# A change to a kernel

A Trainium2 kernel in Tile. Each change is traced through the code before it is run; then its result is given, and at the end why.

## The inputs

From the reference program:

~~~python
D_MODEL = 1024
BATCH = 1
SEQ = 1024
DEPTH = 1
DEC_BATCH = 1
DEC_SEQ = 64
PAST_LEN = 256
CHUNK = 64
N_SB_HEADS = 8
SB_HEAD_DIM = D_MODEL // N_SB_HEADS
D_SB = N_SB_HEADS * SB_HEAD_DIM
SB_BLOCK = 128
N_SG_GROUPS = 4
D_SG = D_MODEL
SG_GROUP_DIM = D_SG // N_SG_GROUPS
SG_CHUNK = 128
N_MEM = 256
N_MEM_HEADS = 4
MEM_HEAD_DIM = D_MODEL // N_MEM_HEADS
D_MEMQ = N_MEM_HEADS * MEM_HEAD_DIM
N_BRANCH = 3
D_FF = -(-8 * D_MODEL // (3 * 256)) * 256
IN_SIZES = (D_SB, D_SB, D_SB, D_SG, D_SG, D_MEMQ)
D_IN = sum(IN_SIZES) + N_BRANCH * D_MODEL
EPS = 1e-6
kernel_name = "stickbreak_gmlp_memory_stream_encoder"
_first_inputs = setup_inputs
_narrow_inputs = setup_inputs
~~~

The reference program's inputs, by name, type and shape:

~~~text
x_prompt: float32 [1, 1024, 1024]
x_sample: float32 [1, 64, 1024]
cache_sb_k: float32 [1, 1, 256, 8, 128]
cache_sb_v: float32 [1, 1, 256, 8, 128]
cache_mem_k: float32 [1, 1, 256, 4, 256]
cache_mem_v: float32 [1, 1, 256, 4, 256]
mem_prompt: float32 [1, 256, 1024]
g_pre_mix: float32 [1, 1024]
w_in: float32 [1, 1024, 9216]
b_gate: float32 [1, 3072]
ln_sg_g: float32 [1, 1024]
ln_sg_b: float32 [1, 1024]
w_spatial: float32 [1, 4, 128, 128]
b_spatial: float32 [1, 4, 128]
g_mem: float32 [1, 1024]
w_mem_kv: float32 [1, 1024, 2048]
w_branch: float32 [1, 3, 1024, 1024]
w_out: float32 [1, 1024, 1024]
g_post_mix: float32 [1, 1024]
g_pre_ffn: float32 [1, 1024]
w_ffn_in: float32 [1, 1024, 5632]
w_ffn_out: float32 [1, 2816, 1024]
g_post_ffn: float32 [1, 1024]
~~~

## The kernel

This version passes the check below. Parts that the changes do not touch are left out, as marked.

~~~python
import math
from contextlib import ExitStack
import concourse.bass as bass
import concourse.tile as tile
from concourse import mybir
from concourse.masks import make_identity
from concourse._compat import with_exitstack
F32 = mybir.dt.float32
F32R = mybir.dt.float32r
AF = mybir.ActivationFunctionType
ALU = mybir.AluOpType
AX = mybir.AxisListType
P = 128
T = 1088
HT = 544
D = 1024
D_FF = 2816
EPS = 1e-6
NSLOT = 40
NSMALL = 11
SUBS = {"a": (0, 256), "b": (256, 288)}
FGROUPS = [6, 6, 5, 5]
SB_LAG = 3
OT = 24
SG_STEP = 6
N_SPLIT = 3
@with_exitstack
def encoder_layer(
    ctx: ExitStack,
    tc: tile.TileContext,
    x_prompt, x_sample, cache_sb_k, cache_sb_v, cache_mem_k, cache_mem_v, mem_prompt,
    g_pre_mix, w_in, b_gate, ln_sg_g, ln_sg_b, w_spatial, b_spatial, g_mem, w_mem_kv,
    w_branch, w_out, g_post_mix, g_pre_ffn, w_ffn_in, w_ffn_out, g_post_ffn,
    y_prompt, y_sample, sb_k_prompt, sb_v_prompt, mem_k_prompt, mem_v_prompt,
    sb_k_sample, sb_v_sample, sg_v_sample,
):
    nc = tc.nc
    ctx.enter_context(tc.manual_schedule())
    keep = ctx.enter_context(tc.tile_pool(name="keep", bufs=1))
    sm = ctx.enter_context(tc.tile_pool(name="sm", bufs=4))
    arena = ctx.enter_context(tc.tile_pool(name="arena", bufs=1))
    ps = ctx.enter_context(tc.tile_pool(name="ps", bufs=2, space=bass.MemoryType.PSUM))
    dram = ctx.enter_context(tc.tile_pool(name="dram", bufs=1, space=bass.MemoryType.DRAM))
    cnt = [0]
    def nm(s):
        cnt[0] += 1
        return f"{s}_{cnt[0]}"
    def A(shape, dt=F32, s="a"):
        return arena.tile(shape, dt, tag="s", name=nm(s), bufs=NSLOT)
    def U(shape, dt=F32, s="u"):
        return arena.tile(shape, dt, tag="u", name=nm(s), bufs=NSMALL)
    def PB():
        return ps.tile([P, 1024], F32, tag="b", name=nm("pb"), bufs=3)
    def PT():
        return ps.tile([P, 512], F32, tag="t", name=nm("pt"), bufs=2)
    def dtile(shape, s):
        return dram.tile(shape, F32, tag=s, name=s)
    def f32(ap):
        return ap.bitcast(F32)
    def f32r(ap):
        return ap.bitcast(F32R)
    def load(dst, src):
        nc.sync.dma_start(dst, src)
    def store(dst, src):
        nc.sync.dma_start(dst, src)
    def act(out, in_, f=AF.Copy, **kw):
        nc.scalar.activation(out, in_, f, **kw)
    def sub(out, a, b):
        nc.vector.tensor_tensor(out, a, b, op=ALU.subtract)
    def add(out, a, b):
        nc.vector.tensor_tensor(out, a, b, op=ALU.add)
    def mul(out, a, b):
        nc.vector.tensor_tensor(out, a, b, op=ALU.mult)
    def split(src, hi, lo):
        act(hi, src)
        sub(lo, src, f32(hi))
    def mm3(out, wh, wl, xh, xl, start, stop):
        nc.tensor.matmul(out, lhsT=wh, rhs=xh, start=start, stop=False)
        nc.tensor.matmul(out, lhsT=wh, rhs=xl, start=False, stop=False)
        nc.tensor.matmul(out, lhsT=wl, rhs=xh, start=False, stop=stop)
    def tp(out, in_):
        nc.tensor.transpose(out, in_, ident)
    ident = keep.tile([P, P], F32, tag="ident", name="ident")
    make_identity(nc, ident)
    mhalf = keep.tile([P, 1], F32, tag="mhalf", name="mhalf")
    nc.vector.memset(mhalf, -0.5)
    cols = keep.tile([P, 64], F32, tag="cols", name="cols")
    zero = keep.tile([P, P], F32, tag="zero", name="zero")
    nc.gpsimd.memset(zero, 0.0)
    c_gmem, c_gpre, c_gffn, c_lng, c_lnb = [cols[:, 8 * i:8 * i + 8] for i in range(5)]
    c_gate = cols[:, 40:64]
    memk = [dtile([P, 1024], f"memk{h}") for h in range(4)]
    memv = [dtile([P, 1024], f"memv{h}") for h in range(4)]
    mqT = [[dtile([P, T], f"mqT{r}{p}") for p in "hl"] for r in range(8)]
    qT = [[dtile([P, T], f"qT{r}{p}") for p in "hl"] for r in range(8)]
    kT = [[dtile([P, T], f"kT{r}{p}") for p in "hl"] for r in range(8)]
    vS = [[dtile([P, 1024], f"vS{r}{p}") for p in "hl"] for r in range(8)]
    v8S = [dtile([64, P], f"v8S{r}") for r in range(8)]
    uT = [dtile([P, T], f"uT{r}") for r in range(8)]
    vgS = dtile([9, P, D], "vgS")
    gsc = [dtile([P, T], f"gsc{r}") for r in range(24)]
    osc = [dtile([8, P, T], f"osc{i}") for i in range(3)]
    x2sc = [dtile([P, D], f"x2sc{t}") for t in range(9)]
    actS = [dtile([P, T], f"actS{f}") for f in range(22)]
    now = [0]
    due = []
    bg = []
    def later(n, fn):
        due.append((now[0] + n, fn))
    def tick(n=1):
        now[0] += 1
        i = 0
        while i < len(due):
            if due[i][0] <= now[0]:
                due.pop(i)[1]()
            else:
                i += 1
        while n > 0 and bg:
            try:
                next(bg[0])
                n -= 1
            except StopIteration:
                bg.pop(0)
    def drain():
        while bg or due:
            tick()
    raws, wops, steps = [], [], []
    raw_t, wop_t = {}, {}
    nraw, nwop = [0], [0]
    RA = [2]
    LA = [2]
    def get_raw(i):
        while nraw[0] <= min(i + RA[0], len(raws) - 1):
            raw_t[nraw[0]] = raws[nraw[0]]()
            nraw[0] += 1
        return raw_t[i]
    def get_wop(i):
        while nwop[0] <= min(i + LA[0], len(wops) - 1):
            wop_t[nwop[0]] = wops[nwop[0]]()
            nwop[0] += 1
        return wop_t[i]
    pos = [0]
    def run(n, bgn=1):
        for _ in range(n):
            ws, fn = steps[pos[0]]
            pos[0] += 1
            tiles = [get_wop(w) for w in ws]
            fn(tiles)
            for w in ws:
                wop_t.pop(w, None)
            tick(bgn)
    def raw_load(srcs, nk):
        def f():
            r = A([P, nk, 256], F32, "raw")
            w = 256 // len(srcs)
            for i, s in enumerate(srcs):
                load(r[:, :, i * w:(i + 1) * w], s.rearrange("(k p) m -> p k m", p=P))
            return r
        raws.append(f)
        return len(raws) - 1
    def wsplit(src, nk=4):
        t = A([P, 2, nk, P], F32R, "whl")
        split(src, t[:, 0], t[:, 1])
        return t
    X = {}
    def x_alloc(name, s):
        n = SUBS[s][1]
        X[name, s] = (A([P, 4, n], F32R, f"Xh{name}{s}"), A([P, 4, n], F32R, f"Xl{name}{s}"))
    PCOL = {"a": (256, 512), "b": (512, 800), "ab": (256, 800)}
    TCOL = {"a": (0, 256), "b": (256, 544), "ab": (0, 544)}
    def strassen_unit(halves, subs, consume):
        r0 = raw_load(halves[0], 4)
        r1 = raw_load(halves[1], 4)
        st = {}
        lo_, hi_ = TCOL[subs]
        pl, ph = PCOL[subs]
        def blk(i):
            r = get_raw(r0 if i in ("11", "21") else r1)
            return r[:, :, :P] if i[0] == "1" else r[:, :, P:]
# ... lines 180 to 197 left out
        def product(w, xname, post):
            wi = mk(w)
            def f(tiles):
                wt = tiles[0]
                pt = PB()
                for s in subs:
                    c0, c1 = PCOL[s]
                    xh, xl = X[xname, s]
                    for k in range(4):
                        mm3(pt[:, c0:c1], wt[:, 0, k, :], wt[:, 1, k, :], xh[:, k, :], xl[:, k, :], k == 0, k == 3)
                post(pt[:, pl:ph])
            steps.append(([wi], f))
        def C(m, t):
            c = st["c"][m]
            return c[:, t * HT:(t + 1) * HT] if subs == "ab" else c[:, t, :]
        def u():
            return U([P, HT])[:, lo_:hi_]
        def p1(pt):
            st["t1"] = u()
            act(st["t1"], pt)
        def p2(pt):
            if subs == "ab":
                st["c"] = [A([P, T], F32, "c") for _ in range(2)]
            else:
                st["c"] = [(U if subs == "a" else A)([P, 2, hi_ - lo_], F32, "c") for _ in range(2)]
            add(C(0, 0), pt, st["t1"])
        def p6(pt):
            st["U2"] = u()
            add(st["U2"], pt, st["t1"])
        def p7(pt):
            st["U3"] = u()
            add(st["U3"], pt, st["U2"])
        def p5(pt):
            add(C(1, 1), pt, st["U3"])
            st["U4"] = u()
            add(st["U4"], pt, st["U2"])
        def p3(pt):
            add(C(0, 1), pt, st["U4"])
        def p4(pt):
            add(C(1, 0), pt, st["U3"])
            consume(subs, st["c"])
        product("A11", "B11", p1)
# ... lines 240 to 245 left out
    CHUNKS = [(0, "a"), (0, "b"), (1, "a"), (1, "b")]
    def xchunk(k, t, s):
        xh, xl = X[f"B{k // 4 + 1}{t + 1}", s]
        return xh[:, k % 4, :], xl[:, k % 4, :]
    def conv_pair(parts, xf, halves, evac, post=None):
        rs = [raw_load(srcs, nk) for srcs, nk in parts]
        def mk(i, m):
            nk = parts[i][1]
            def f():
                return wsplit(get_raw(rs[i])[:, :, m * P:(m + 1) * P], nk)
            wops.append(f)
            return len(wops) - 1
        for m in range(2):
            ws = [mk(i, m) for i in range(len(parts))]
            K = sum(nk for _, nk in parts)
            def f(tiles, m=m, K=K):
                for hi, chunks in enumerate(halves):
                    pt = PB()
                    for (t, s, out) in chunks:
                        k = 0
                        for i, (_, nk) in enumerate(parts):
                            for kk in range(nk):
                                xh, xl = xf(k, t, s)
                                mm3(out(pt), tiles[i][:, 0, kk, :], tiles[i][:, 1, kk, :], xh, xl,
                                    k == 0, k == K - 1)
                                k += 1
                    evac(m, hi, pt)
                    if post:
                        post(m, hi)
                    if hi < len(halves) - 1:
                        tick()
            steps.append((ws, f))
    def cols_of(a, b):
        return lambda pt: pt[:, a:b]
    HALVES = [[(t, "a", cols_of(256, 512)), (t, "b", cols_of(512, 800))] for t in range(2)]
    def tile_rows(i):
        if i < 8:
            return [((i % 2) * HT + (i // 2) * P, P)]
        return [(512, 32), (HT + 512, 32)]
    def segs(i, prompt, sample):
        r = 0
        for t0, n in tile_rows(i):
            a = t0
            while a < t0 + n:
                e = min(t0 + n, 1024) if a < 1024 else t0 + n
                src = prompt[a:e, :] if a < 1024 else sample[a - 1024:e - 1024, :]
                yield src, r, e - a
                r += e - a
                a = e
    def nrows(i):
        return P if i < 8 else 64
    def load_tile(i, prompt, sample, s="xt"):
        t = A([P, D], F32, s)
        if i == 8:
            nc.gpsimd.memset(t[64:, :], 0.0)
        for src, r, n in segs(i, prompt, sample):
            load(t[r:r + n, :], src)
        return t
    def pipeline(seqs):
        n = max(a + len(st) for a, st in seqs)
        for t in range(n):
            for a, st in seqs:
                if 0 <= t - a < len(st):
                    st[t - a]()
            yield
    def rstd_of(ss, n):
        r = sm.tile([P, 1], F32, tag="rstd", name=nm("rstd"))
        nc.vector.tensor_scalar(r, ss, 1.0 / n, EPS, op0=ALU.mult, op1=ALU.add)
        nc.gpsimd.tensor_tensor(r, r, mhalf, op=ALU.pow)
        return r
    def rms_stages(x, out, dve=True):
        d = {}
        def sq():
            ss = sm.tile([P, 1], F32, tag="ss1", name=nm("ss1"))
            xx, oo = x(), out()
            act(A([P, D], F32, "junk") if oo is xx else oo, xx, AF.Square, accum_out=ss)
            d["r"] = rstd_of(ss, D)
        def sc():
            nc.vector.tensor_scalar(out(), x(), d["r"], None, op0=ALU.mult)
        return [sq, sc]
    def tr8(src):
        pt = PB().rearrange("p (k q) -> p k q", k=8)
        for k in range(8):
            tp(pt[:, k, :], src[:, k * P:(k + 1) * P])
        return pt
    def psub(out, a, b):
        nc.gpsimd.tensor_tensor(out, a, b, op=ALU.subtract)
    def form_stages(j, get, gcol):
        s = "a" if j < 2 else "b"
        c = (j % 2) * P if j < 4 else 256
        n = P if j < 4 else 32
        d = {}
        g = gcol.unsqueeze(2).to_broadcast([P, 8, n])
        def put(name, src):
            hi, lo = X[name, s]
            split(src, hi[:, :, c:c + n], lo[:, :, c:c + n])
        def f0():
            if s not in XA:
                XA.add(s)
                for n_ in XN:
                    x_alloc(n_, s)
            b0 = d["b0"] = (A if n == P else U)([P, 8, n], F32, "bt0")
            if j < 4:
                mul(b0, tr8(get(2 * j)), g)
            else:
                p = tr8(get(8))
                b1 = d["b1"] = U([P, 8, n], F32, "bt1")
                mul(b0, p[:, :, :32], g)
                mul(b1, p[:, :, 32:64], g)
        def f1():
            if j < 4:
                b1 = d["b1"] = A([P, 8, n], F32, "bt1")
                mul(b1, tr8(get(2 * j + 1)), g)
            put("B11", d["b0"][:, :4])
        def f2():
            b0, b1 = d["b0"], d["b1"]
            d["v"] = b0[:, :4], b0[:, 4:], b1[:, :4], b1[:, 4:]
            b11, b21, b12, b22 = d["v"]
            psub(b11, b12, b11)
            put("B21", b21)
            put("B22", b22)
        def f3():
            b11, b21, b12, b22 = d["v"]
            psub(b12, b22, b12)
            sub(b22, b22, b11)
            put("T1", b11)
        def f4():
            b11, b21, b12, b22 = d["v"]
            put("T3", b12)
            sub(b21, b21, b22)
            put("T2", b22)
        def f5():
            put("T4", d["v"][1])
        return [f0, f1, f2, f3, f4, f5]
    XA = set()
    XN = ["B11", "B21", "T2", "T3", "T1", "B22", "T4"]
    MH = {}
    def memkv_pair(h, kv):
        col = kv * D + h * 256
        parts = [([w_mem_kv[0, kh * 512:(kh + 1) * 512, col:col + 256]], 4) for kh in range(2)]
        st = {}
        def evac(m, hi, pt):
            if m == 0:
                st["t"] = U([P, 2, 256], F32, "mkT")
            act(st["t"][:, m, :], pt[:, :256])
            if m == 1:
                later(1, fin)
        def fin():
            t = st["t"]
            pt = PT().rearrange("p (m d) -> p m d", m=2)
            for m in range(2):
                for dt in range(2):
# ... lines 398 to 403 left out
            def put():
                store(dst[0, 0, :, h, :].rearrange("(m p) d -> p m d", p=P), o)
                store((memv if kv else memk)[h], f32(hl).rearrange("p s m d -> p (s m d)"))
# ... lines 407 to 413 left out
    def win_halves(col):
        return [[w_in[0, kh * 512:(kh + 1) * 512, col:col + 256]] for kh in range(2)]
    def rows_out(dst, f=None):
        def g(p):
            def consume(subs, c):
                for m in range(2):
                    if f is not None:
                        act(c[m], c[m], f)
                def put():
                    for m in range(2):
                        store(dst[2 * p + m], c[m])
                later(2, put)
            return consume
        return g
    def split_out(dst, c):
        hi = A([P, T], F32R, "rowh")
        act(hi, c)
        sub(c, c, f32(hi))
        def put():
            store(dst[0], f32(hi))
            store(dst[1], c)
        later(2, put)
    def q_out(dst):
        def g(p):
            def consume(subs, c):
                for m in range(2):
                    later(m, lambda m=m: split_out(dst[2 * p + m], c[m]))
            return consume
        return g
    def gates_out(p):
        def consume(subs, c):
            for m in range(2):
                r = 2 * p + m
                act(c[m], c[m], AF.Sigmoid, bias=c_gate[:, r:r + 1])
            def put():
                for m in range(2):
                    store(gsc[2 * p + m], c[m])
            later(2, put)
        return consume
# ... lines 453 to 455 left out
            def g():
                pt = PT()
                blocks = [0, 1, 2, 3] if q == 0 else [4, 5, 6, 7] if q == 1 else [8]
                for i, b in enumerate(blocks):
                    a = b * P if b < 8 else T - P
                    tp(pt[:, i * P:(i + 1) * P], c[:, a:a + P])
                if q < 2:
                    act(o[:, 4 * q:4 * q + 4, :], pt.rearrange("p (i d) -> p i d", i=4))
                else:
                    act(o[64:, 8, :], pt[64:, :P])
                    later(1, lambda: fin(o))
# ... lines 467 to 469 left out
    def tm_store(dst_p, dst_s, h, o):
        store(dst_p[0, 0, :, h, :].rearrange("(j p) d -> p j d", p=P), o[:, :8, :])
        store(dst_s[0, 0, :, h, :], o[64:, 8, :])
    def k_out(p):
        def consume(subs, c):
            for m in range(2):
                h = 2 * p + m
                def fin(o, h=h, m=m):
                    tm_store(sb_k_prompt, sb_k_sample, h, o)
                    later(m, lambda: split_out(kT[h], c[m]))
                transposed(c[m], fin)
        return consume
# ... lines 482 to 485 left out
                def fin(o, h=h):
                    tm_store(sb_v_prompt, sb_v_sample, h, o)
                    store(v8S[h], o[64:, 8, :])
                    hi, lo = A([P, 1024], F32R, "vrh"), A([P, 1024], F32, "vrl")
                    ov = o[:, :8, :].rearrange("p j d -> p (j d)")
                    act(hi, ov)
                    sub(lo, ov, f32(hi))
                    def put():
                        store(vS[h][0], f32(hi))
                        store(vS[h][1], lo)
                    later(2, put)
                transposed(c[m], fin)
        return consume
    def vg_out(p):
        def consume(subs, c):
            for m in range(2):
                ct = 2 * p + m
                act(c[m], c[m], AF.Gelu_apprx_tanh)
                def fin(o, ct=ct):
                    store(vgS[:8, :, ct * P:(ct + 1) * P].rearrange("t p d -> p t d"), o[:, :8, :])
                    store(vgS[8, :64, ct * P:(ct + 1) * P], o[64:, 8, :])
                transposed(c[m], fin)
        return consume
    COL = {n: i * D for i, n in enumerate(["q", "k", "v", "u", "sv", "mq", "g"])}
# ... lines 510 to 514 left out
    BR = [2, 1, 0]
    M = {}
    def load_o(b, t, s):
        o0, n = SUBS[s]
        a = t * HT + o0
        for kh in range(2):
            r = A([P, 4, n], F32, "oraw")
            load(r, osc[b][kh * 4:kh * 4 + 4, :, a:a + n].rearrange("k p n -> p k n"))
            name = f"B{kh + 1}{t + 1}"
            x_alloc(name, s)
            split(r, *X[name, s])
    XR = {}
    def merged_to_x(t):
        a = t * HT
        for s in "ab":
            o0, n = SUBS[s]
            for k2 in range(4):
                if t == 0:
                    XR[s, k2] = (A([P, 2, 2, n], F32R, "Xrh"), A([P, 2, 2, n], F32R, "Xrl"))
                hi, lo = XR[s, k2]
                for k in range(2):
                    split(M["acc"][2 * k2 + k][:, a + o0:a + o0 + n], hi[:, k, t, :], lo[:, k, t, :])
    GROUPS = [(0, 256, [0, 1]), (384, 160, [3, 4]), (256, 128, [2])]
    def halves_of(row, g):
        c, n, _ = GROUPS[g]
        return row.rearrange("p (t n) -> p t n", t=2)[:, :, c:c + n]
    def group_out(pt, g):
        n = GROUPS[g][1]
        return pt[:, :2 * n].rearrange("p (t n) -> p t n", t=2)
    def branch_pair(bi, b, p):
        parts = [([w_branch[0, b, kh * 512:(kh + 1) * 512, p * 256:p * 256 + 256]], 4) for kh in range(2)]
        def evac(m, t, pt):
            c = 2 * p + m
            src = pt[:, 256:800]
            if t == 0:
                g = M["g"] = A([P, T], F32, "grow")
                load(g, gsc[b * 8 + c])
                if bi == 0:
                    M["acc"][c] = A([P, T], F32, "acc")
            dst = M["acc"][c][:, t * HT:(t + 1) * HT]
            g = M["g"][:, t * HT:(t + 1) * HT]
            if bi == 0:
                mul(dst, src, g)
            else:
                mul(g, src, g)
                add(dst, dst, g)
        def post(m, t):
            if p == 3 and m == 1:
                if bi < 2:
                    for s in "ab":
                        load_o(BR[bi + 1], t, s)
                else:
                    merged_to_x(t)
        conv_pair(parts, xchunk, HALVES, evac, post)
    M["acc"] = {}
    for bi, b in enumerate(BR):
        for p in range(4):
            branch_pair(bi, b, p)
    n_branch = len(steps) - n_mem - n_win
    def post_stages(i, get_yT, gpost, res_load, d):
        def ld():
            d["x"] = res_load()
        def tr():
            get = get_yT()
            pt = d["pt"] = PB()
            for m in range(8):
                tp(pt[:, m * P:(m + 1) * P], get(m))
            ss = sm.tile([P, 1], F32, tag="ss1", name=nm("ss2"))
            d["o"] = A([P, D], F32, "o2")
            act(d["o"], pt, AF.Square, accum_out=ss)
            d["r"] = rstd_of(ss, D)
        def sc():
            nc.vector.scalar_tensor_tensor(d["o"], d.pop("pt"), d["r"], gpost, op0=ALU.mult, op1=ALU.mult)
        def res():
            add(d["o"], d["o"], d["x"])
        return [ld, tr, sc, res]
    def tile_cols(Y, i, c):
        j = i // 2
        if i < 8:
            a = j * P - c
            return lambda m: Y[m // 2][:, m % 2, i % 2, a:a + P]
        pad = A([P, 8, P], F32, "ypad")
        nc.gpsimd.memset(pad[:, :, 64:], 0.0)
        for q in range(4):
            nc.vector.tensor_copy(pad[:, 2 * q:2 * q + 2, :64].rearrange("p m (t n) -> p m t n", t=2),
                                  Y[q][:, :, :, 512 - c:544 - c])
        return lambda m: pad[:, m, :]
    def mix_tail(js, Y, c):
        H = {}
        seqs = []
        tiles = [i for j in js for i in ([2 * j, 2 * j + 1] if j < 4 else [8])]
        for n, i in enumerate(tiles):
            d = H[i] = {}
            st = post_stages(i, lambda i=i: tile_cols(Y, i, c), M["gpost"],
                             lambda i=i: load_tile(i, x_prompt[0], x_sample[0], "xres"), d)
            def keep_x2(i=i, d=d):
                later(1, lambda o=d["o"]: store(x2sc[i], o))
            a, b = rms_stages(lambda d=d: d["o"], lambda d=d: d["x"])
            seqs.append((2 * n, st + [lambda a=a, k=keep_x2: (k(), a()), lambda b=b, d=d: (b(), d.pop("o"))]))
        e = 2 * (len(tiles) - 1) + 6
        for q, j in enumerate(js):
            seqs.append((e + 3 * q, form_stages(j, lambda i: H[i].pop("x"), c_gffn)))
        yield from pipeline(seqs)
    def out_pair(s, p):
        parts = [([w_out[0, kh * 512:(kh + 1) * 512, p * 256:p * 256 + 256]], 4) for kh in range(2)]
        c, n = SUBS[s]
        def evac(m_, hi, pt):
            m = 2 * p + m_
            if m == 0:
                M["Y"] = {}
            if m % 2 == 0:
                M["Y"][m // 2] = A([P, 2, 2, n], F32, "yT")
            act(M["Y"][m // 2][:, m % 2], pt.rearrange("p (t c) -> p t c", t=2)[:, :, :n])
            if m == 7:
                bg.append(mix_tail([0, 1] if s == "a" else [2, 3, 4], M["Y"], c))
        def xf(k, t, s_):
            hi, lo = XR[s, k // 2]
            return hi[:, k % 2, t, :], lo[:, k % 2, t, :]
        conv_pair(parts, xf, [[(t, s, cols_of(512 * t, 512 * t + n)) for t in range(2)]], evac)
    for s in "ab":
        for p in range(4):
            out_pair(s, p)
    n_out = len(steps) - n_mem - n_win - n_branch
    def ffn_in_unit(f, subs):
        ca, cb = f * P, D_FF + f * P
        halves = [[w_ffn_in[0, kh * 512:(kh + 1) * 512, ca:ca + P], w_ffn_in[0, kh * 512:(kh + 1) * 512, cb:cb + P]]
                  for kh in range(2)]
        def consume(subs, c):
            act(c[0], c[0], AF.Silu)
            mul(c[0], c[0], c[1])
            dst = actS[f]
            if subs != "ab":
                a, b = TCOL[subs]
                dst = dst.rearrange("p (t n) -> p t n", t=2)[:, :, a:b]
            later(2, lambda: store(dst, c[0]))
        strassen_unit(halves, subs, consume)
    for subs in "ab":
        for f in range(N_SPLIT):
            ffn_in_unit(f, subs)
    for f in range(N_SPLIT, 22):
        ffn_in_unit(f, "ab")
    n_fin = len(steps) - n_mem - n_win - n_branch - n_out
    ACT = {}
    def load_act(f):
        r = A([P, T], F32, "actr")
        load(r, actS[f])
        hi, lo = A([P, T], F32R, "acth"), A([P, T], F32R, "actl")
        split(r, hi, lo)
        ACT[f] = (hi, lo)
    f0 = 0
    fgs = []
    for ng in FGROUPS:
        fgs.append(list(range(f0, f0 + ng)))
        f0 += ng
    def fout_pair(gi, p, g):
        fs = fgs[gi]
        n0 = (len(fs) + 1) // 2
        pr = [(fs[0], n0), (fs[0] + n0, len(fs) - n0)]
        parts = [([w_ffn_out[0, a * P:(a + n) * P, p * 256:p * 256 + 256]], n) for a, n in pr]
        def xf(k, t, s):
            hi, lo = ACT[fs[k]]
            a = t * HT + SUBS[s][0]
            return hi[:, a:a + SUBS[s][1]], lo[:, a:a + SUBS[s][1]]
        def evac(m_, hi, pt):
            m = 2 * p + m_
            if g is None:
                if gi == 0 and hi == 0:
                    M["yacc"][m] = A([P, T], F32, "yacc")
                dst = M["yacc"][m][:, hi * HT:(hi + 1) * HT]
                if gi == 0:
                    nc.vector.tensor_copy(dst, pt[:, 256:800])
                else:
                    add(dst, dst, pt[:, 256:800])
            else:
                dst = halves_of(M["yacc"][m], g)
                add(dst, dst, group_out(pt, g))
                if m == 7:
                    bg.append(ffn_tail(GROUPS[g][2]))
        def post(m_, hi):
            m = 2 * p + m_
            if gi + 1 < len(fgs) and hi == 1 and m < len(fgs[gi + 1]):
                load_act(fgs[gi + 1][m])
        if g is None:
            conv_pair(parts, xf, HALVES, evac, post)
        else:
            conv_pair(parts, lambda k, t, s: tuple(halves_of(r, g) for r in ACT[fs[k]]),
                      [[(0, "", lambda pt: group_out(pt, g))]], evac)
    def yacc_cols(i):
        j = i // 2
        if i < 8:
            a = (i % 2) * HT + j * P
            return lambda m: M["yacc"][m][:, a:a + P]
        pad = A([P, 8, P], F32, "ypad")
        nc.gpsimd.memset(pad[:, :, 64:], 0.0)
        for m in range(8):
            nc.vector.tensor_copy(pad[:, m, :64].rearrange("p (t n) -> p t n", t=2),
                                  M["yacc"][m].rearrange("p (t n) -> p t n", t=2)[:, :, 512:])
        return lambda m: pad[:, m, :]
    def ffn_tail(js):
        seqs = []
        for n, i in enumerate([i for j in js for i in ([2 * j, 2 * j + 1] if j < 4 else [8])]):
            def res_load(i=i):
                xt = A([P, D], F32, "x2r")
                load(xt, x2sc[i])
                return xt
            d = {}
            st = post_stages(i, lambda i=i: yacc_cols(i), M["gpost2"], res_load, d)
            def put(i=i, d=d):
                y = d["o"]
                for dst, r, nr in segs(i, y_prompt[0], y_sample[0]):
                    store(dst, y[r:r + nr, :])
            seqs.append((n, st + [put]))
        yield from pipeline(seqs)
    M["yacc"] = {}
    for gi in range(len(fgs)):
        for g in range(3) if gi == len(fgs) - 1 else (None,):
            for p in range(4):
                fout_pair(gi, p, g)
    n_fout = len(steps) - n_mem - n_win - n_branch - n_out - n_fin
    CR = {}
    def cross_load(h):
# ... lines 736 to 738 left out
        s["q"] = [(A([P, T], F32, "mqh"), A([P, T], F32, "mql")) for _ in range(2)]
        load(s["k"].rearrange("p s m d -> p (s m d)"), memk[h])
        for dt in range(2):
            for i in range(2):
                load(s["q"][dt][i], mqT[2 * h + dt][i])
        load(cc[:, 0], cache_mem_k[0, 0, :, h, :].rearrange("(m p) d -> p m d", p=P))
        load(s["v"].rearrange("p s m d -> p (s m d)"), memv[h])
        load(cc[:, 1], cache_mem_v[0, 0, :, h, :].rearrange("(m p) d -> p m d", p=P))
        s["q"] = [(f32r(a), f32r(b)) for a, b in s["q"]]
        s["k"], s["v"] = f32r(s["k"]), f32r(s["v"])
    def cross_prep(h):
        s = CR[h]
        t = PT().rearrange("p (d m) -> p d m", d=2)
        for dt in range(2):
            for m in range(2):
                tp(t[:, dt, m * P:(m + 1) * P], s["cc"][:, 0, m, dt * P:(dt + 1) * P])
        s["c"] = A([P, 2, 2, 256], F32R, "chl")
        split(t, s["c"][:, 0], s["c"][:, 1])
        s["o"] = [A([P, T], F32, "mosb") for _ in range(2)]
        yield
    def cross_all():
        scale = 256 ** -0.5
        es, pts, sums = {}, {}, {}
        def sc(h, g):
            s = CR[h]
            nt = 4 if g < 2 else 1
            kk = s["k"] if g < 2 else s["c"]
            z = (PB() if g < 2 else PT())[:, :nt * 256].rearrange("p (t m) -> p t m", t=nt)
            for ti in range(nt):
                a = (g * 4 + ti) * P if g < 2 else T - P
                for dt in range(2):
                    qh, ql = s["q"][dt]
                    mm3(z[:, ti, :], qh[:, a:a + P], ql[:, a:a + P], kk[:, 0, dt, :], kk[:, 1, dt, :], dt == 0, dt == 1)
            mx = sm.tile([P, 4], F32, tag="mx", name=nm("mx"))
            sume = sm.tile([P, 4], F32, tag="sume", name=nm("sume"))
            e = A([P, 4, 256], F32, "e")
            nc.vector.tensor_reduce(mx[:, :nt], z, axis=AX.X, op=ALU.max)
            nc.vector.tensor_scalar(mx[:, :nt], mx[:, :nt], -scale, None, op0=ALU.mult)
            for ti in range(nt):
                act(e[:, ti, :], z[:, ti, :], AF.Exp, bias=mx[:, ti:ti + 1], scale=scale,
                    accum_out=sume[:, ti:ti + 1])
            es[h, g], sums[h, g] = e, sume
        def nrm(h, g):
            nt = 4 if g < 2 else 1
            e, sume = es[h, g], sums.pop((h, g))
            nc.vector.reciprocal(sume[:, :nt], sume[:, :nt])
            for ti in range(nt):
                nc.vector.tensor_scalar(e[:, ti, :], e[:, ti, :], sume[:, ti:ti + 1], None, op0=ALU.mult)
        def trp(h, g):
            e = es.pop((h, g))
# ... lines 789 to 825 left out
                def put():
                    for dt in range(2):
                        store(osc[2][2 * h + dt], o[dt])
# ... lines 829 to 851 left out
    SG = {}
# ... lines 853 to 880 left out
    def sg_norm():
        for i in range(9):
# ... lines 883 to 892 left out
            st = sm.tile([P, 2, 6], F32, tag="bnst", name=nm("bnst"))
            mv = sm.tile([P, 2], F32, tag="bnmv", name=nm("bnmv"))
# ... lines 895 to 897 left out
            r = sm.tile([P, 1], F32, tag="rstd", name=nm("rstd"))
# ... lines 899 to 909 left out
    def sg_spatial():
        vus = {}
        def ld(ct):
            sl = slice(ct * P, (ct + 1) * P)
            v, u = A([P, 9, P], F32, "vct"), A([P, T], F32, "urow")
            load(v[:, :8, :], vgS[:8, :, sl].rearrange("t p d -> p t d"))
            load(v[:64, 8, :], vgS[8, :64, sl])
            load(u, uT[ct])
            vus[ct] = v, u
# ... lines 919 to 944 left out
    SB = {}
    def sb_load(h):
        s = SB[h] = {}
        for n, src, w in (("k", kT, T), ("q", qT, T), ("vv", vS, 1024)):
# ... lines 949 to 964 left out
    def sb_prep(h):
        s = SB[h]
        t = PT()
        for m in range(2):
            tp(t[:, m * P:(m + 1) * P], s["c"][:, m, :])
        ks = s["ks"]
        split(t[:, :256], ks[:, 0, :256], ks[:, 1, :256])
        for i in range(2):
            nc.gpsimd.tensor_copy(ks[:, i, 256:], f32(s["k"][i][:, 1024:]))
        yield
    BATCH = [[(0, 0), (2, 128), (1, 512)], [(3, 0), (8, 512)], [(4, 0)], [(5, 0)], [(6, 0)], [(7, 0)]]
    def length(i):
        return 320 if i == 8 else (i + 1) * P
# ... lines 978 to 992 left out
    def sb_all():
        scale = 128 ** -0.5
        masks = sb_masks()
        Ps, As, ATs, osb = {}, {}, {}, {}
        def z(h, b):
# ... lines 998 to 1001 left out
            L = sum(length(i) for i, _ in BATCH[b])
# ... lines 1003 to 1025 left out
        def scan(h, b):
            pr, beta = Ps.pop((h, b)), As[h, b]
            L = sum(length(i) for i, _ in BATCH[b])
            nc.vector.tensor_tensor_scan(pr[:, :L][:, ::-1], pr[:, :L][:, ::-1], masks[b][:, ::-1], 1.0,
                                         op0=ALU.mult, op1=ALU.max)
            mul(beta[:, :L - 1], beta[:, :L - 1], pr[:, 1:L])
        def trp(h, b):
# ... lines 1033 to 1047 left out
            for i, j0, nb in segs_:
# ... lines 1049 to 1058 left out
                for q in range((nb + 3) // 4):
                    n = min(4, nb - 4 * q)
                    hi, lo = ATs[h, g][q]
                    parts.append((t[:, j0 + 4 * q:j0 + 4 * q + n, :], hi[:, :n, o:o + P], lo[:, :n, o:o + P]))
            for src, hi, lo in parts:
                act(hi, src)
            for src, hi, lo in parts:
                sub(lo, src, f32(hi))
        def av(h, g):
            s = SB[h]
            pt = PT()
            if h not in osb:
                osb[h] = A([P, T], F32, "osb")
            if g == 8:
                f = ATs.pop((h, 8))
                for j in range(3):
                    vv = s["c"][:, 2 + j, :] if j < 2 else s["v8"]
                    nc.tensor.matmul(pt[:, :P], lhsT=vv, rhs=f[:, j, :], start=j == 0, stop=j == 2)
                act(osb[h][:, 1024:], pt[:, 64:P])
                return
            vh, vl = s["vv"]
            at = ATs.pop((h, g))
            nb = 2 * g + 2
            for j in range(nb):
                hi, lo = at[j // 4]
                mm3(pt[:, :256], vh[:, j, :], vl[:, j, :], hi[:, j % 4, :], lo[:, j % 4, :], j == 0, j == nb - 1)
            act(osb[h][:, g * 256:(g + 1) * 256], pt[:, :256])
            if g == 3:
                o = osb.pop(h)
                later(2, lambda: store(osc[0][h], o))
                del SB[h]
        AFTER = {0: [0], 1: [1, 8], 3: [2], 5: [3]}
        items = [(h, b) for h in range(8) for b in range(6)]
        prep = iter(())
        N = len(items)
        for n in range(N + SB_LAG + 1):
            if n < N:
# ... lines 1096 to 1103 left out
                if n == N - 1:
                    SB["z_done"] = True
                yield
            if 0 <= n - SB_LAG < N:
                trp(*items[n - SB_LAG])
                yield
            if 0 <= n - 1 < N:
                scan(*items[n - 1])
            next(prep, None)
            if 0 <= n - SB_LAG - 1 < N:
                h, b = items[n - SB_LAG - 1]
                for g in AFTER.get(b, []):
                    av(h, g)
                    yield
    mt = []
    for j in range(2):
        xt = A([P, D], F32, "mt")
        load(xt, mem_prompt[0, j * P:(j + 1) * P, :])
        mt.append(xt)
    get_raw(0)
    vecs = U([64, P], F32, "vecs")
    for r, (v, n) in enumerate(((g_mem, 8), (g_pre_mix, 8), (g_pre_ffn, 8), (ln_sg_g, 8), (ln_sg_b, 8), (b_gate, 24))):
        load(vecs[8 * r:8 * r + n, :], v.rearrange("o (r p) -> (o r) p", p=P))
    pt = PT()
    nc.tensor.transpose(pt[:, :64], vecs, ident[:64, :64])
    nc.vector.tensor_copy(cols, pt[:, :64])
    MH["h"] = [A([P, 4, 256], F32R, "memh") for _ in range(2)]
    MH["l"] = [A([P, 4, 256], F32R, "meml") for _ in range(2)]
    mh = []
    for j in range(2):
        st = rms_stages(lambda j=j: mt[j], lambda j=j: mt[j])
        def fm(j=j):
            bt = A([P, 8, P], F32, "bt")
            mul(bt, tr8(mt[j]), c_gmem.unsqueeze(2).to_broadcast([P, 8, P]))
            for q in range(2):
                split(bt[:, 4 * q:4 * q + 4], MH["h"][q][:, :, j * P:(j + 1) * P],
                      MH["l"][q][:, :, j * P:(j + 1) * P])
        mh.append((j, st + [fm]))
    for _ in pipeline(mh):
        pass
    mt.clear()
    def x_bg():
        H = {}
        seqs = []
        for i in range(9):
            def ld(i=i):
                H[i] = load_tile(i, x_prompt[0], x_sample[0])
            seqs.append((2 * i, [ld] + rms_stages(lambda i=i: H[i], lambda i=i: H[i])))
        for j in range(5):
            seqs.append((2 * min(2 * j + 1, 8) + 3, form_stages(j, lambda i: H.pop(i), c_gpre)))
        yield from pipeline(seqs)
    RA[0] = 1
    bg.append(x_bg())
    run(n_mem, 2)
    drain()
    RA[0] = 2
    run(7 * 8)
    bg.append(sg_norm())
    run(7 * 12)
    bg.append(sg_setup())
    run(7 * 4)
    bg.append(sg_spatial())
    run(n_win - 7 * 25)
    def cross_start():
        cross_load(0)
        yield
        yield
        yield
        yield
        yield from cross_prep(0)
    def other():
        sb_load(0)
        for _ in range(4):
            yield
        yield from sb_prep(0)
        yield from sb_all()
    bg.append(cross_start())
    run(7)
    cr, ot = cross_all(), other()
    for n, _ in enumerate(cr):
        tick(1)
        if n >= OT:
            next(ot)
    while "z_done" not in SB:
        next(ot)
        tick(1)
    LA[0] = 4
    bg.append(ot)
    run(n_branch)
    drain()
    M["gpost"] = A([P, D], F32, "gpost")
    load(M["gpost"], g_post_mix.to_broadcast([P, D]))
    XA.clear()
    M["acc"].clear()
    LA[0] = 2
    run(n_out, 3)
    XR.clear()
    run(7 * N_SPLIT, 2)
    drain()
    del M["gpost"]
    run(n_fin - 7 * N_SPLIT)
    LA[0] = 4
    drain()
    M["gpost2"] = A([P, D], F32, "gpost2")
    load(M["gpost2"], g_post_ffn.to_broadcast([P, D]))
    for f in fgs[0]:
        load_act(f)
    run(n_fout, 2)
    drain()
_INS = ['x_prompt', 'x_sample', 'cache_sb_k', 'cache_sb_v', 'cache_mem_k', 'cache_mem_v', 'mem_prompt',
        'g_pre_mix', 'w_in', 'b_gate', 'ln_sg_g', 'ln_sg_b', 'w_spatial', 'b_spatial', 'g_mem', 'w_mem_kv',
        'w_branch', 'w_out', 'g_post_mix', 'g_pre_ffn', 'w_ffn_in', 'w_ffn_out', 'g_post_ffn']
_OUTS = [((1, 1024, 1024), 'float32'), ((1, 64, 1024), 'float32'),
         ((1, 1, 1024, 8, 128), 'float32'), ((1, 1, 1024, 8, 128), 'float32'),
         ((1, 1, 256, 4, 256), 'float32'), ((1, 1, 256, 4, 256), 'float32'),
         ((1, 1, 64, 8, 128), 'float32'), ((1, 1, 64, 8, 128), 'float32'),
         ((1, 1, 64, 1024), 'float32')]
def kernel(**inputs):
    import numpy as _np
    import concourse.bacc as _bacc
    import concourse.tile as _tile
    from concourse import mybir as _mybir
    from concourse.bass_utils import run_bass_kernel_spmd as _run
    nc = _bacc.Bacc("TRN2", target_bir_lowering=False, num_devices=1)
    arrays, args = {}, []
    for name in _INS:
        a = _np.ascontiguousarray(inputs[name])
        arrays[f"in_{name}_dram"] = a
        args.append(nc.dram_tensor(f"in_{name}_dram", a.shape, _mybir.dt.from_np(a.dtype), kind="ExternalInput").ap())
    for i, (shape, dtype) in enumerate(_OUTS):
        dt = _mybir.dt.from_np(_np.dtype(dtype))
        args.append(nc.dram_tensor(f"out_{i}_dram", shape, dt, kind="ExternalOutput").ap())
# ... lines 1236 to 1240 left out
~~~

## The check

Each version is built for the chip and then run in the instruction-level simulator with its race detector on. The run must end, and the outputs must be finite and agree with the reference within bounds. A version can fail by a data race, a semaphore race, a deadlock, NaN or inf, wrong values, a read of memory that it has not written, or a refusal by the build. The simulator fills memory that was never written with NaN and refuses most reads of bytes that still belong to an earlier tile. Tile gives a tile its slot at its first write; tiles of one tag take their slots in the order in which the code first writes them, while other ready work may be reordered; a deadlock over slots is found when the kernel is built.

## Change 1, to the kernel above

~~~diff
--- before.py
+++ after.py
@@ -79,16 +79,20 @@
         nc.tensor.matmul(out, lhsT=wh, rhs=xl, start=False, stop=False)
         nc.tensor.matmul(out, lhsT=wl, rhs=xh, start=False, stop=stop)
     def tp(out, in_):
-        nc.tensor.transpose(out, in_, ident)
+        n = in_.shape[0]
+        nc.tensor.transpose(out, in_, ident[:n, :n])
     ident = keep.tile([P, P], F32, tag="ident", name="ident")
     make_identity(nc, ident)
     mhalf = keep.tile([P, 1], F32, tag="mhalf", name="mhalf")
     nc.vector.memset(mhalf, -0.5)
-    cols = keep.tile([P, 64], F32, tag="cols", name="cols")
+    cols = keep.tile([P, 80], F32, tag="cols", name="cols")
     zero = keep.tile([P, P], F32, tag="zero", name="zero")
     nc.gpsimd.memset(zero, 0.0)
     c_gmem, c_gpre, c_gffn, c_lng, c_lnb = [cols[:, 8 * i:8 * i + 8] for i in range(5)]
     c_gate = cols[:, 40:64]
+    c_gpm, c_gpf = cols[:, 64:72], cols[:, 72:80]
+    ones1 = keep.tile([P, 1], F32, tag="ones1", name="ones1")
+    nc.vector.memset(ones1, 1.0)
     memk = [dtile([P, 1024], f"memk{h}") for h in range(4)]
     memv = [dtile([P, 1024], f"memv{h}") for h in range(4)]
     mqT = [[dtile([P, T], f"mqT{r}{p}") for p in "hl"] for r in range(8)]
@@ -295,9 +299,7 @@
     def nrows(i):
         return P if i < 8 else 64
     def load_tile(i, prompt, sample, s="xt"):
-        t = A([P, D], F32, s)
-        if i == 8:
-            nc.gpsimd.memset(t[64:, :], 0.0)
+        t = A([P, D], F32, s)[:nrows(i)]
         for src, r, n in segs(i, prompt, sample):
             load(t[r:r + n, :], src)
         return t
@@ -309,24 +311,26 @@
                     st[t - a]()
             yield
     def rstd_of(ss, n):
-        r = sm.tile([P, 1], F32, tag="rstd", name=nm("rstd"))
+        r = sm.tile([P, 1], F32, tag="rstd", name=nm("rstd"))[:ss.shape[0]]
         nc.vector.tensor_scalar(r, ss, 1.0 / n, EPS, op0=ALU.mult, op1=ALU.add)
-        nc.gpsimd.tensor_tensor(r, r, mhalf, op=ALU.pow)
+        nc.gpsimd.tensor_tensor(r, r, mhalf[:ss.shape[0]], op=ALU.pow)
         return r
-    def rms_stages(x, out, dve=True):
+    def rms_stages(x, out):
         d = {}
         def sq():
-            ss = sm.tile([P, 1], F32, tag="ss1", name=nm("ss1"))
             xx, oo = x(), out()
-            act(A([P, D], F32, "junk") if oo is xx else oo, xx, AF.Square, accum_out=ss)
+            n = xx.shape[0]
+            ss = sm.tile([P, 1], F32, tag="ss1", name=nm("ss1"))[:n]
+            act(A([P, D], F32, "junk")[:n] if oo is xx else oo, xx, AF.Square, accum_out=ss)
             d["r"] = rstd_of(ss, D)
         def sc():
-            nc.vector.tensor_scalar(out(), x(), d["r"], None, op0=ALU.mult)
+            act(out(), x(), scale=d["r"])
         return [sq, sc]
     def tr8(src):
         pt = PB().rearrange("p (k q) -> p k q", k=8)
+        n = src.shape[0]
         for k in range(8):
-            tp(pt[:, k, :], src[:, k * P:(k + 1) * P])
+            tp(pt[:, k, :n], src[:, k * P:(k + 1) * P])
         return pt
     def psub(out, a, b):
         nc.gpsimd.tensor_tensor(out, a, b, op=ALU.subtract)
@@ -571,49 +575,48 @@
         for p in range(4):
             branch_pair(bi, b, p)
     n_branch = len(steps) - n_mem - n_win
-    def post_stages(i, get_yT, gpost, res_load, d):
+    def post_stages(i, cols_y, cols_sq, res_load, d):
+        n = nrows(i)
         def ld():
             d["x"] = res_load()
         def tr():
-            get = get_yT()
-            pt = d["pt"] = PB()
+            get_y, get_sq = cols_y(), cols_sq()
+            pt = d["pt"] = PB()[:n]
+            s1 = PT()[:n, :1]
             for m in range(8):
-                tp(pt[:, m * P:(m + 1) * P], get(m))
-            ss = sm.tile([P, 1], F32, tag="ss1", name=nm("ss2"))
-            d["o"] = A([P, D], F32, "o2")
-            act(d["o"], pt, AF.Square, accum_out=ss)
-            d["r"] = rstd_of(ss, D)
+                nc.tensor.matmul(s1, lhsT=get_sq(m), rhs=ones1, start=m == 0, stop=m == 7)
+            for m in range(8):
+                tp(pt[:, m * P:(m + 1) * P], get_y(m))
+            d["r"] = rstd_of(s1, D)
         def sc():
-            nc.vector.scalar_tensor_tensor(d["o"], d.pop("pt"), d["r"], gpost, op0=ALU.mult, op1=ALU.mult)
-        def res():
-            add(d["o"], d["o"], d["x"])
-        return [ld, tr, sc, res]
+            d["o"] = A([P, D], F32, "o2")[:n]
+            nc.vector.scalar_tensor_tensor(d["o"], d.pop("pt"), d["r"], d["x"], op0=ALU.mult, op1=ALU.add)
+        return [ld, tr, sc]
     def tile_cols(Y, i, c):
-        j = i // 2
+        a = i // 2 * P - c
         if i < 8:
-            a = j * P - c
             return lambda m: Y[m // 2][:, m % 2, i % 2, a:a + P]
-        pad = A([P, 8, P], F32, "ypad")
-        nc.gpsimd.memset(pad[:, :, 64:], 0.0)
+        pad = U([P, 8, 64], F32, "ypad")
         for q in range(4):
-            nc.vector.tensor_copy(pad[:, 2 * q:2 * q + 2, :64].rearrange("p m (t n) -> p m t n", t=2),
-                                  Y[q][:, :, :, 512 - c:544 - c])
+            nc.vector.tensor_copy(pad[:, 2 * q:2 * q + 2, :].rearrange("p m (t n) -> p m t n", t=2),
+                                  Y[q][:, :, :, a:a + 32])
         return lambda m: pad[:, m, :]
-    def mix_tail(js, Y, c):
+    def mix_tail(js, Y, SQ, c):
         H = {}
         seqs = []
         tiles = [i for j in js for i in ([2 * j, 2 * j + 1] if j < 4 else [8])]
         for n, i in enumerate(tiles):
             d = H[i] = {}
-            st = post_stages(i, lambda i=i: tile_cols(Y, i, c), M["gpost"],
+            st = post_stages(i, lambda i=i: tile_cols(Y, i, c), lambda i=i: tile_cols(SQ, i, c),
                              lambda i=i: load_tile(i, x_prompt[0], x_sample[0], "xres"), d)
             def keep_x2(i=i, d=d):
-                later(1, lambda o=d["o"]: store(x2sc[i], o))
+                later(1, lambda o=d["o"]: store(x2sc[i][:nrows(i)], o))
             a, b = rms_stages(lambda d=d: d["o"], lambda d=d: d["x"])
             seqs.append((2 * n, st + [lambda a=a, k=keep_x2: (k(), a()), lambda b=b, d=d: (b(), d.pop("o"))]))
-        e = 2 * (len(tiles) - 1) + 6
+        e = 2 * (len(tiles) - 1) + 5
         for q, j in enumerate(js):
-            seqs.append((e + 3 * q, form_stages(j, lambda i: H[i].pop("x"), c_gffn)))
+            i = min(2 * j + 1, 8)
+            seqs.append((2 * tiles.index(i) + 5, form_stages(j, lambda i: H[i].pop("x"), c_gffn)))
         yield from pipeline(seqs)
     def out_pair(s, p):
         parts = [([w_out[0, kh * 512:(kh + 1) * 512, p * 256:p * 256 + 256]], 4) for kh in range(2)]
@@ -621,12 +624,14 @@
         def evac(m_, hi, pt):
             m = 2 * p + m_
             if m == 0:
-                M["Y"] = {}
+                M["Y"], M["SQ"] = {}, {}
             if m % 2 == 0:
-                M["Y"][m // 2] = A([P, 2, 2, n], F32, "yT")
-            act(M["Y"][m // 2][:, m % 2], pt.rearrange("p (t c) -> p t c", t=2)[:, :, :n])
+                M["Y"][m // 2], M["SQ"][m // 2] = A([P, 2, 2, n], F32, "yT"), A([P, 2, 2, n], F32, "ysq")
+            src = pt.rearrange("p (t c) -> p t c", t=2)[:, :, :n]
+            act(M["Y"][m // 2][:, m % 2], src, scale=c_gpm[:, m:m + 1])
+            act(M["SQ"][m // 2][:, m % 2], src, AF.Square)
             if m == 7:
-                bg.append(mix_tail([0, 1] if s == "a" else [2, 3, 4], M["Y"], c))
+                bg.append(mix_tail([0, 1] if s == "a" else [2, 3, 4], M["Y"], M["SQ"], c))
         def xf(k, t, s_):
             hi, lo = XR[s, k // 2]
             return hi[:, k % 2, t, :], lo[:, k % 2, t, :]
@@ -687,9 +692,16 @@
                     add(dst, dst, pt[:, 256:800])
             else:
                 dst = halves_of(M["yacc"][m], g)
+                n = GROUPS[g][1]
+                if m == 0:
+                    M["SQ"] = {}
+                if m % 2 == 0:
+                    M["SQ"][m // 2] = A([P, 2, 2, n], F32, "ysq")
                 add(dst, dst, group_out(pt, g))
+                act(M["SQ"][m // 2][:, m % 2], dst, AF.Square)
+                act(dst, dst, scale=c_gpf[:, m:m + 1])
                 if m == 7:
-                    bg.append(ffn_tail(GROUPS[g][2]))
+                    bg.append(ffn_tail(GROUPS[g][2], M["SQ"], GROUPS[g][0]))
         def post(m_, hi):
             m = 2 * p + m_
             if gi + 1 < len(fgs) and hi == 1 and m < len(fgs[gi + 1]):
@@ -700,25 +712,24 @@
             conv_pair(parts, lambda k, t, s: tuple(halves_of(r, g) for r in ACT[fs[k]]),
                       [[(0, "", lambda pt: group_out(pt, g))]], evac)
     def yacc_cols(i):
-        j = i // 2
+        c = i // 2 * P
         if i < 8:
-            a = (i % 2) * HT + j * P
+            a = (i % 2) * HT + c
             return lambda m: M["yacc"][m][:, a:a + P]
-        pad = A([P, 8, P], F32, "ypad")
-        nc.gpsimd.memset(pad[:, :, 64:], 0.0)
+        pad = U([P, 8, 64], F32, "ypad")
         for m in range(8):
-            nc.vector.tensor_copy(pad[:, m, :64].rearrange("p (t n) -> p t n", t=2),
-                                  M["yacc"][m].rearrange("p (t n) -> p t n", t=2)[:, :, 512:])
+            nc.vector.tensor_copy(pad[:, m, :].rearrange("p (t n) -> p t n", t=2),
+                                  M["yacc"][m].rearrange("p (t n) -> p t n", t=2)[:, :, c:c + 32])
         return lambda m: pad[:, m, :]
-    def ffn_tail(js):
+    def ffn_tail(js, SQ, c):
         seqs = []
         for n, i in enumerate([i for j in js for i in ([2 * j, 2 * j + 1] if j < 4 else [8])]):
             def res_load(i=i):
-                xt = A([P, D], F32, "x2r")
-                load(xt, x2sc[i])
+                xt = A([P, D], F32, "x2r")[:nrows(i)]
+                load(xt, x2sc[i][:nrows(i)])
                 return xt
             d = {}
-            st = post_stages(i, lambda i=i: yacc_cols(i), M["gpost2"], res_load, d)
+            st = post_stages(i, lambda i=i: yacc_cols(i), lambda i=i: tile_cols(SQ, i, c), res_load, d)
             def put(i=i, d=d):
                 y = d["o"]
                 for dst, r, nr in segs(i, y_prompt[0], y_sample[0]):
@@ -1121,12 +1132,15 @@
         load(xt, mem_prompt[0, j * P:(j + 1) * P, :])
         mt.append(xt)
     get_raw(0)
-    vecs = U([64, P], F32, "vecs")
-    for r, (v, n) in enumerate(((g_mem, 8), (g_pre_mix, 8), (g_pre_ffn, 8), (ln_sg_g, 8), (ln_sg_b, 8), (b_gate, 24))):
-        load(vecs[8 * r:8 * r + n, :], v.rearrange("o (r p) -> (o r) p", p=P))
+    vecs = U([80, P], F32, "vecs")
+    r = 0
+    for v, n in ((g_mem, 8), (g_pre_mix, 8), (g_pre_ffn, 8), (ln_sg_g, 8), (ln_sg_b, 8), (b_gate, 24),
+                 (g_post_mix, 8), (g_post_ffn, 8)):
+        load(vecs[r:r + n, :], v.rearrange("o (r p) -> (o r) p", p=P))
+        r += n
     pt = PT()
-    nc.tensor.transpose(pt[:, :64], vecs, ident[:64, :64])
-    nc.vector.tensor_copy(cols, pt[:, :64])
+    tp(pt[:, :80], vecs)
+    nc.vector.tensor_copy(cols, pt[:, :80])
     MH["h"] = [A([P, 4, 256], F32R, "memh") for _ in range(2)]
     MH["l"] = [A([P, 4, 256], F32R, "meml") for _ in range(2)]
     mh = []
@@ -1191,8 +1205,6 @@
     bg.append(ot)
     run(n_branch)
     drain()
-    M["gpost"] = A([P, D], F32, "gpost")
-    load(M["gpost"], g_post_mix.to_broadcast([P, D]))
     XA.clear()
     M["acc"].clear()
     LA[0] = 2
@@ -1200,14 +1212,16 @@
     XR.clear()
     run(7 * N_SPLIT, 2)
     drain()
-    del M["gpost"]
-    run(n_fin - 7 * N_SPLIT)
+    run(n_fin - 7 * N_SPLIT - 7)
+    def fout_start():
+        yield
+        for f in fgs[0]:
+            load_act(f)
+            yield
+    bg.append(fout_start())
+    run(7)
     LA[0] = 4
     drain()
-    M["gpost2"] = A([P, D], F32, "gpost2")
-    load(M["gpost2"], g_post_ffn.to_broadcast([P, D]))
-    for f in fgs[0]:
-        load_act(f)
     run(n_fout, 2)
     drain()
 _INS = ['x_prompt', 'x_sample', 'cache_sb_k', 'cache_sb_v', 'cache_mem_k', 'cache_mem_v', 'mem_prompt',
~~~

### Trace

1. Hunks in order.
 - `tp`: identity sliced to `in_.shape[0]`.
 - `cols` grows from 64 to 80 columns. New `c_gpm`, `c_gpf` and `ones1` (pool `keep`).
 - `load_tile`: the pad memset goes, and tile 8 is a 64-row view.
 - `rstd_of`, `rms_stages`, `tr8`: row counts follow the operand; the final scaling moves to ScalarE.
 - `post_stages`: sum of squares by matmul into a `PT()` column (tag "t"); `sc` fuses the residual; `res` goes.
 - `tile_cols`, `yacc_cols`: pads are `U([P, 8, 64])`, no memset.
 - `mix_tail`: takes `SQ`; forms start earlier.
 - `out_pair`, `fout_pair`: new "ysq" tiles (tag "s") and gain scaling.
 - `ffn_tail`: takes `SQ, c`.
 - `vecs`: 80 rows. The `gpost` and `gpost2` tiles go.
 - `fout_start` loads ACT during the last FFN-in unit.

2. Gain columns. The counter `r` runs 0, 8, 16, 24, 32, 40, then 64 after the 24 rows of `b_gate`, then 72, ending at 80. `c_gpm = cols[:, 64:72]` holds g_post_mix and `72:80` holds g_post_ffn. `tp(pt[:, :80], vecs)` has an [80,128] input, `ident[:80, :80]` and a [128,80] output. All 80 columns are copied before any use.

3. Do the 64-row views read unwritten rows? For i=8, `tile_rows` gives two 32-row pieces, and `segs` puts them in rows 0..63. Square, scale and `tr8` use 64 rows. `tp(pt[:, k, :n], ...)` writes columns 0..63, and f0 reads `p[:, :, :32]` and `p[:, :, 32:64]`. `x2sc[8]` is stored and reloaded as `[:64]`, and `put` uses `y[0:32]` and `y[32:64]`. No unwritten byte is read. The `oo is xx` test still holds, since both lambdas return the one stored view, `H[i]`.

4. Indices of `tile_cols`, `a = i // 2 * P - c`. Sub "a": c=0, a=0 or 128, n=256. Sub "b": c=256, a=0, 128, and for tile 8 a=256, ending at 288=n. FFN groups: c=384, n=160 gives a=0 for tiles 6 and 7, and 128..160 for tile 8; c=256, n=128 gives a=0. In `yacc_cols`, tile 8 reads 512..544. The pad order (t, 32) equals `tile_rows(8)`. All are in range.

5. Arithmetic. In `out_pair`, Y is src·g and SQ is src², both from PSUM. In `fout_pair` the order is `add`, Square into SQ, then `act(dst, dst, scale=...)`, so SQ holds unscaled squares. The three groups cover disjoint columns, so each is scaled once. `s1` sums 1024 channels: lhsT [128,n], ones [128,1], output [n,1], `start=m == 0`. `rstd_of(s1, D)` then divides by 1024. `sc` computes (yᵀ·g)·r + x, with one PSUM tensor input and x in SBUF. This equals the old result.

6. Operand legality. The Trainium skill's ScalarE page lets scale be a per-partition [P,1] operand and leaves any function's operands the same whichever table is read. Copy with a pointer scale therefore suits the hardware; the builder's own check is unseen. GpSimd's pow reads `r` and `mhalf`, both SBUF; only VectorE reads `s1` from PSUM.

7. PSUM slots. Tag "t" has two buffers of one bank and "b" three of two banks: eight banks, unchanged. `s1` ends within `tr`. `pt` lives from `tr` to the next stage's `sc`; in `ffn_tail` tile n's `sc` precedes tile n+1's `tr` in the same trip, because `pipeline` walks `seqs` in order. The accumulation shares its bank with nothing else. No conflict.

8. Do the earlier forms read `x` too soon? Tile n starts at 2n and its stages are ld, tr, sc, (k,a), b at +0..+4. Form j starts at 2·index+5, one trip after `b` of its last tile: tile 1 ends at 6, form 0 starts at 7; tile 8 ends at 12, form 4 starts at 13. `e` is dead. `a()` overwrites `x` only after `sc` has used it.

9. Could 40 "s" slots deadlock with SQ added? In out "b", XR b holds 8. `mix_tail` "a" runs trips 0-2 after step a7, 3-5 after b0, 6-8 after b1, 9-11 after b2, 12-14 after b3. Y and SQ of "a" die at trip 7, before the X tiles are first written (trip 8 on). At trip 12: XR 8, raw 4, whl 2, Y and SQ of "b" 4, X 14, two bt and one x at most beside T4's write, plus one spare: 36. At step b7: X 14, XR 8, Y and SQ 8, raw 4, whl 4: 38.

10. `mix_tail` "b" runs three trips after b7, then two per FFN step. Trip 8: X a 14, Y and SQ 8, raw 4, whl 2, x 3, o 2, bt 2, B11 2: 37; one more whl next step makes 38. Trip 9 frees 8 before B21 and B22 are written. Trip 12: X 28, whl 2, the remaining raw 2 (unit 0's wops are all made), bt 2, x 2, o 1: 37. The temporaries of lines 180 to 197 are unseen, so two or so slots of margin cannot be confirmed there.

11. `fout_start`. Its first advance loads nothing; steps 1 to 6 of the last unit load f=0..5, each leaving two tiles. Each product is the last use of one X name, freeing four. After step 1: X 20, ACT 2, actr 1, c 2, raw 4, whl 2: 31, falling later. `actS[0..5]` were stored many units before, through tracked DRAM tiles.

12. FFN-out. At m=7 of group 0: ACT 24, yacc 8, whl 6, raw 2: 40. The old code had gpost2 too, 41, and passed: both halves' matmuls have their own PB tiles and free whl and ACT without waiting for yacc[7]. The load is now one lower. In the last group: ACT 10, yacc 8, SQ 4+1, raw 4, whl 4, x 3, o 2: 36; SQ of group 0 dies at trip 4, before the second new SQ tile.

13. "u" slots: a pad is 2048 B against 2176 B for [P,544]. Two pads live only inside `tr`, at product index 3 of a unit. Formerly form 4's two U tiles lay across that index (trips 20 to 25), so its load is not higher.

14. SBUF bytes: 40·4608 = 184320, 11·2176 = 23936, keep about 1408, sm about 900: near 210560 of about 208 KiB. Growth is 64 bytes for `cols` and one small column; hidden `keep` tiles are not counted.

15. Weighing. No index, value or ordering fault was found. The riskiest new access is the SQ read in `tr` together with its slots, closed by Y and SQ dying at the last tile's `tr` before most X tiles are written. The residual doubts are slot margin in unseen strassen lines (deadlock) and the builder's view of Copy with a pointer scale. The forecast is a pass.

Verdict before the run: it passes the check (chance of passing: 80 in 100).

### Result

The version passed the check.

## Why change 1 passed

A near version produced NaN or inf:

~~~text
NonfiniteError: pt_7_249 has 2048 nan elements, 20%
~~~

From that version to this one:

~~~diff
--- before.py
+++ after.py
@@ -1134,7 +1134,9 @@
     get_raw(0)
     vecs = U([80, P], F32, "vecs")
-    for r, (v, n) in enumerate(((g_mem, 8), (g_pre_mix, 8), (g_pre_ffn, 8), (ln_sg_g, 8), (ln_sg_b, 8), (b_gate, 24),
-                            (g_post_mix, 8), (g_post_ffn, 8))):
-        load(vecs[8 * r:8 * r + n, :], v.rearrange("o (r p) -> (o r) p", p=P))
+    r = 0
+    for v, n in ((g_mem, 8), (g_pre_mix, 8), (g_pre_ffn, 8), (ln_sg_g, 8), (ln_sg_b, 8), (b_gate, 24),
+                 (g_post_mix, 8), (g_post_ffn, 8)):
+        load(vecs[r:r + n, :], v.rearrange("o (r p) -> (o r) p", p=P))
+        r += n
     pt = PT()
     tp(pt[:, :80], vecs)
~~~

The easiest place to break is the packing of the gain rows. `b_gate` fills 24 rows, so a tile row offset is no longer eight times the loop index once anything follows it. The change keeps a running offset, `load(vecs[r:r + n, :], ...)` then `r += n`: 0, 8, 16, 24, 32, 40, 64, 72, ending at 80. Every row of `vecs` is written before `tp(pt[:, :80], vecs)`, and `c_gpm` and `c_gpf` find their vectors at 64 and 72.

The near version used `8 * r` from `enumerate`. `g_post_mix`, index 6, went to rows 48 to 55, and `g_post_ffn`, index 7, to rows 56 to 63, over the last 16 rows of `b_gate`. Rows 64 to 79 were never written. The transpose carried them into 16 columns of 128 partitions: 2048 of 80·128 = 10240 elements, the message's 20%. The rule, that unwritten memory holds NaN, comes from the stated check; the offsets come from the code.

In the kernel before the change `b_gate` was last, at 8·5 = 40, and `vecs` had 64 rows, so `8 * r` was right there. Had the NaN not stopped the run, the gate biases would also have been wrong (not run).

The trace in hindsight. The forecast was right. Step 2 decided it: it ran the counter through the 24-row `b_gate` to 64, 72 and 80, and placed both post gains where `c_gpm` and `c_gpf` read.

The offsets, pipeline trips, column ranges and byte sums recount as written.

The slot counts of steps 9 to 11 and 13 rest partly on left-out strassen lines, and step 14's `sm` total is an estimate. The pass settles two open doubts: the slots suffice at build, and the builder takes a Copy with a pointer scale. It says nothing about a chip.

To carry over. When entries are appended to a packed buffer after one of a different size, recompute every offset by hand and check that the union of the written rows covers exactly what is read.
